# A change to a kernel

A Trainium2 kernel in Tile. Each change is traced through the code before it is run; then its result is given, and at the end why.

## The inputs

From the reference program:

~~~python
D_MODEL = 1024
BATCH = 1
SEQ = 512
DEPTH = 2
DEC_BATCH = 1
DEC_SEQ = 256
PAST_LEN = 128
HEAD_DIM = 64
A_WIDTH = D_MODEL // 2
A_HEADS = A_WIDTH // HEAD_DIM
B_WIDTH = D_MODEL - A_WIDTH
IN_AB = 3 * A_WIDTH + 3 * B_WIDTH
DILATED_BRANCHES = ((128, 1), (512, 4), (2048, 16))
CONV_WIDTH = 3
ROPE_THETA = 500000.0
ROPE_DIM = HEAD_DIM // 4
RWKV_HEAD = 64
RWKV_HEADS = D_MODEL // RWKV_HEAD
DECAY_LORA = 64
AAA_LORA = 64
GATE_LORA = 128
GN_EPS = 64e-5
N_MEM = 256
CA_HEADS = 4
CA_HEAD_DIM = D_MODEL // CA_HEADS
FF_RAW = -(-8 * D_MODEL // 3)
D_FF = -(-FF_RAW // 256) * 256
N_EVEN = (DEPTH + 1) // 2
N_ODD = DEPTH // 2
RMS_EPS = 1e-6
NEG_INF = -1e30
kernel_name = 'hybrid_dilated_conv_rwkv7_encoder'
~~~

The reference program's inputs, by name, type and shape:

~~~text
x_prompt: float32 [1, 512, 1024]
x_sample: float32 [1, 256, 1024]
mem_prompt: float32 [1, 256, 1024]
mem_sample: float32 [1, 256, 1024]
norm_mix: float32 [2, 1024]
norm_cross: float32 [2, 1024]
norm_mem: float32 [2, 1024]
norm_ffn: float32 [2, 1024]
norm_final: float32 [1024]
ab_w_in: float32 [1, 1024, 3072]
ab_w_out: float32 [1, 1024, 1024]
ab_conv: float32 [1, 3, 512]
rw_mu: float32 [1, 6, 1024]
rw_wr: float32 [1, 1024, 1024]
rw_wk: float32 [1, 1024, 1024]
rw_wv: float32 [1, 1024, 1024]
rw_wo: float32 [1, 1024, 1024]
rw_w0: float32 [1, 2, 1024]
rw_w1: float32 [1, 2, 1024, 64]
rw_w2: float32 [1, 2, 64, 1024]
rw_a0: float32 [1, 2, 1024]
rw_a1: float32 [1, 2, 1024, 64]
rw_a2: float32 [1, 2, 64, 1024]
rw_g1: float32 [1, 1024, 128]
rw_g2: float32 [1, 128, 1024]
rw_kk: float32 [1, 1024]
rw_ka: float32 [1, 1024]
rw_rk: float32 [1, 16, 64]
rw_lnx_w: float32 [1, 1024]
rw_lnx_b: float32 [1, 1024]
ca_wq: float32 [2, 1024, 1024]
ca_wkv: float32 [2, 1024, 2048]
ca_wo: float32 [2, 1024, 1024]
ffn_wgu: float32 [2, 1024, 5632]
ffn_wdown: float32 [2, 2816, 1024]
~~~

## The kernel

This version passes the check below. Parts that the changes do not touch are left out, as marked.

~~~python
from contextlib import ExitStack, contextmanager
import concourse.bass as bass
import concourse.tile as tile
from concourse import mybir
from concourse.masks import make_identity
F32 = mybir.dt.float32
F32R = mybir.dt.float32r
I32 = mybir.dt.int32
AF = mybir.ActivationFunctionType
OP = mybir.AluOpType
AX = mybir.AxisListType
PSUM = bass.MemoryType.PSUM
D = 1024
KT = 8
SP, SS = 512, 256
T = SP + SS
SEQS = ((0, SP), (SP, T))
# ... lines 18 to 20 left out
class Net:
# ... lines 22 to 41 left out
    def dense(self):
        with ExitStack() as c:
# ... lines 44 to 50 left out
            yield
    @contextmanager
    def phase(self, name="ph"):
        with self.tc.tile_pool(name=name, bufs=1, reuse_waits="tile") as p:
            old, self.ph = getattr(self, "ph", None), p
            yield p
            self.ph = old
    def consts(self):
        nc, a = self.nc, self.a
        self.ident = self.cst.tile([128, 128], F32, name="ident")
        make_identity(nc, self.ident)
# ... lines 62 to 77 left out
        for t0 in range(0, n_rows, 128):
            n = min(128, n_rows - t0)
            stage = self.tp.tile([128, 128], F32, name="pstage", bufs=1)
            for i, rr in enumerate(rows):
                if rr is None:
# ... lines 83 to 88 left out
                flat = bass.AP(tensor=f.tensor, offset=f.offset + (lo - i) * 128, ap=[[128, hi - lo], [1, 128]])
                nc.sync.dma_start(stage[lo - t0:hi - t0, :], flat)
            ps = self.psm.tile([128, 128], F32, name="sm")
            nc.tensor.transpose(ps[:, :n], stage[:n, :], self.ident[:n, :n])
# ... lines 93 to 96 left out
    def load_x(self, srcs):
        nc = self.nc
        for src, (s0, s1) in zip(srcs, SEQS):
            for t0 in range(s0, s1, 128):
                st = self.ph.tile([128, D], F32, name="xstage", bufs=3)
                nc.sync.dma_start(st, src[t0 - s0:t0 - s0 + 128, :])
                for h in range(2):
                    ps = self.psm.tile([128, 4, 128], F32, name="sm")
                    for i in range(4):
                        nc.tensor.transpose(ps[:, i, :], st[:, (4 * h + i) * 128:(4 * h + i + 1) * 128], self.ident)
                    for i in range(4):
                        nc.any.tensor_copy(self.x[4 * h + i][:, t0:t0 + 128], ps[:, i, :])
    def rsqrt(self, v, n, eps, scale):
        nc = self.nc
        w = self.tp.tile([128, 16], F32, name="rs_w")
        nc.vector.tensor_scalar(w[:, :n], v, scale, eps, op0=OP.mult, op1=OP.add)
        return self.rsqrt_of(w, n)
    def rsqrt_of(self, w, n):
# ... lines 115 to 118 left out
        nc.vector.tensor_single_scalar(b[:, :n], w[:, :n].bitcast(I32), 1, op=OP.arith_shift_right)
        nc.vector.tensor_scalar(y[:, :n].bitcast(I32), b[:, :n], -1.0, float(0x5f3759df), op0=OP.mult, op1=OP.add)
        for _ in range(4):
            nc.vector.tensor_mul(t[:, :n], y[:, :n], y[:, :n])
            nc.vector.scalar_tensor_tensor(t[:, :n], t[:, :n], -0.5, w[:, :n], op0=OP.mult, op1=OP.mult)
            nc.vector.scalar_tensor_tensor(y[:, :n], t[:, :n], 1.5, y[:, :n], op0=OP.add, op1=OP.mult)
        return y
    def spread(self, y, n):
        nc = self.nc
        bc = self.big("bc").rearrange("p (t c) -> p t c", t=6)
        nc.vector.tensor_copy(bc[:, :n], y[:, :n].unsqueeze(2).to_broadcast([128, n, 128]))
        ps = self.pmm.tile([128, T], F32, name="mm")
        for t in range(n):
            nc.tensor.transpose(ps[:, t * 128:(t + 1) * 128], bc[:, t, :], self.ident)
        r = self.nrm.tile([128, T], F32, name="rstd", bufs=2)
        nc.scalar.copy(r[:, :n * 128], ps[:, :n * 128])
# ... lines 135 to 137 left out
        ps = self.psm.tile([128, 8], F32, name="sm")
# ... lines 139 to 142 left out
    def split(self, src, g=None, n=T, tag="xs", bufs=16):
# ... lines 144 to 147 left out
        if g is None:
            nc.scalar.copy(hi[:, :n], src)
            nc.vector.tensor_sub(lo[:, :n], src, hi[:, :n].bitcast(F32))
        else:
            nc.scalar.activation(hi[:, :n], src, AF.Copy, scale=g)
            nc.vector.scalar_tensor_tensor(lo[:, :n], src, g, hi[:, :n].bitcast(F32), op0=OP.mult, op1=OP.subtract)
        return hi[:, :n], lo[:, :n]
    def norm_in(self, name, l):
        nc = self.nc
        out, acc = [], None
        for m in range(KT):
            out.append(self.split(self.x[m], self.p(name, l, m)))
            sq = self.big("sq")
            if acc is None:
# ... lines 162 to 167 left out
    def wcols(self, w, r0, nk, c0, n):
# ... lines 169 to 171 left out
        for g0 in range(c0, c0 + n, W):
            g = min(W, c0 + n - g0)
            raw = self.wp.tile([128, nk, W], F32, name="wraw", bufs=2)
            nc.sync.dma_start(raw[:, :, :g], w[r0:r0 + nk * 128, g0:g0 + g].rearrange("(k p) c -> p k c", p=128))
            yield from self.wsplit(raw, nk, g, cw)
    def wsplit(self, raw, nk, g, cw):
        nc = self.nc
        for j in range(0, g, cw):
# ... lines 180 to 182 left out
            nc.scalar.copy(hi[:, :, :m], raw[:, :, j:j + m])
            nc.vector.tensor_sub(lo[:, :, :m], raw[:, :, j:j + m], hi[:, :, :m].bitcast(F32))
            for i in range(0, m, 128):
                yield hi[:, :, i:i + 128], lo[:, :, i:i + 128]
    def mm(self, ps, w, xs, start=True, stop=True, seqs=SEQS):
        nc = self.nc
        hi, lo = w
        n = len(xs)
        for k in range(n):
            xh, xl = xs[k]
            wh, wl = hi[:, k, :], lo[:, k, :]
            for s0, s1 in seqs:
                nc.tensor.matmul(ps[:, s0:s1], lhsT=wh, rhs=xh[:, s0:s1], start=start and k == 0, stop=False)
                nc.tensor.matmul(ps[:, s0:s1], lhsT=wh, rhs=xl[:, s0:s1], start=False, stop=False)
                nc.tensor.matmul(ps[:, s0:s1], lhsT=wl, rhs=xh[:, s0:s1], start=False, stop=stop and k == n - 1)
    def ffn(self, l):
# ... lines 199 to 201 left out
        for h0, h1 in ((0, 8), (8, 16), (16, 22)):
            hid = []
            for j in range(h0, h1, 2):
                wg = self.wcols(gu, 0, 8, j * 128, 256)
                wu = self.wcols(gu, 0, 8, DFF + j * 128, 256)
                for i in range(2):
                    pg = self.pmm.tile([128, T], F32, name="mm")
                    self.mm(pg, next(wg), xs)
                    g = self.big("g")
                    nc.vector.tensor_mul(g, pg, rstd)
                    th = self.big("th")
                    nc.scalar.activation(th, g, AF.Tanh, scale=0.5)
                    pu = self.pmm.tile([128, T], F32, name="mm")
                    self.mm(pu, next(wu), xs)
                    u = self.big("u")
                    nc.vector.scalar_tensor_tensor(u, pu, 0.5, rstd, op0=OP.mult, op1=OP.mult)
                    nc.vector.tensor_mul(u, u, g)
                    nc.vector.scalar_tensor_tensor(u, th, 1.0, u, op0=OP.add, op1=OP.mult)
                    hid.append(self.split(u, tag="hid", bufs=16))
            for m, w in enumerate(self.wcols(dn, h0 * 128, h1 - h0, 0, D)):
                ps = self.pmm.tile([128, T], F32, name="mm")
                self.mm(ps, w, hid)
                nc.vector.tensor_add(self.x[m], self.x[m], ps)
    def mem_kv(self, l):
# ... lines 226 to 228 left out
        for t in range(4):
            st.append(self.mst.tile([128, D], F32, name="mst", bufs=4))
# ... lines 231 to 237 left out
        for m in range(KT):
            ps = self.psm.tile([128, 512], F32, name="sm")
            for t in range(4):
                nc.tensor.transpose(ps[:, t * 128:(t + 1) * 128], st[t][:, m * 128:(m + 1) * 128], self.ident)
            ms.append(self.split(ps, self.p("norm_mem", l, m), 512))
        K = self.kv.tile([128, KT, 512], F32, name="K")
        V = self.kv.tile([128, 4, D], F32, name="V")
        for m, w in enumerate(self.wcols(a["ca_wkv"][l], 0, 8, 0, 2 * D)):
            ps = self.pmm.tile([128, T], F32, name="mm")
            self.mm(ps, w, ms, seqs=((0, 512),))
            if m < KT:
                nc.scalar.copy(K[:, m, :], ps[:, :512])
# ... lines 250 to 252 left out
            nc.scalar.copy(v, ps[:, :512])
            p2 = self.psm.tile([128, 4, 128], F32, name="sm")
            for t in range(4):
                nc.tensor.transpose(p2[:, t, :], v[:, t * 128:(t + 1) * 128], self.ident)
            nc.vector.tensor_copy(V[:, :, m * 128:(m + 1) * 128], p2)
        return K, V
    def ca(self, l, kv):
# ... lines 260 to 263 left out
        for h in range(4):
            q = []
            for i in range(2):
                ps = self.pmm.tile([128, T], F32, name="mm")
                self.mm(ps, next(wq), xs)
                q.append(self.ph.tile([128, T], F32, name="q", bufs=3))
                nc.vector.tensor_mul(q[i], ps, rstd)
            pT = self.ph.tile([128, 2, T], F32, name="pT", bufs=1)
            for t2 in range(3):
# ... lines 273 to 280 left out
                nc.vector.reduce_max(mx, ps, axis=AX.X, negate=True)
# ... lines 282 to 284 left out
                for i in range(2):
                    nc.scalar.activation(p[:, i], ps[:, i], AF.Exp, bias=mx[:, i:i + 1], scale=1.0 / 16,
# ... lines 287 to 291 left out
                for i in range(2):
                    for f in range(2):
                        nc.tensor.transpose(p2[:, f, i, :], p[:, i, f * 128:(f + 1) * 128], self.ident)
                nc.scalar.copy(pT[:, :, t2 * 256:(t2 + 1) * 256], p2.rearrange("p f i t -> p f (i t)"))
            o = []
            for c in range(2):
                ps = self.pmm.tile([128, T], F32, name="mm")
                for s, (s0, s1) in enumerate(SEQS):
                    for f in range(2):
                        nc.tensor.matmul(ps[:, s0:s1], lhsT=V[:, 2 * s + f, (2 * h + c) * 128:(2 * h + c + 1) * 128],
                                         rhs=pT[:, f, s0:s1], start=f == 0, stop=f == 1)
                o.append(self.split(ps, tag="o", bufs=4))
            for m, w in enumerate(self.wcols(a["ca_wo"][l], h * 256, 2, 0, D)):
                ps = self.pmm.tile([128, T], F32, name="mm")
                self.mm(ps, w, o)
                nc.vector.tensor_add(self.x[m], self.x[m], ps)
    def mixer0_tables(self, pool):
# ... lines 309 to 312 left out
        for i in range(2):
            for s0, s1 in SEQS:
                nc.sync.dma_start(self.rot[i][:, s0:s1], a["rot"][i, :, :s1 - s0])
        self.cnt = pool.tile([128, NS], BF, name="cnt")
        self.mask = pool.tile([128, NS], BF, name="mask")
        ph = self.ph
# ... lines 319 to 323 left out
        nc.gpsimd.iota(d, pattern=[[1, NS]], base=-384, channel_multiplier=-1)
        nc.vector.tensor_copy(df, d)
        for i, (win, dil) in enumerate(((128, 1), (512, 4), (2048, 16))):
            nc.vector.tensor_scalar(g, df, float(win // 2), None, op0=OP.is_le)
            nc.vector.tensor_scalar(f, df, float(-(win // 2)), None, op0=OP.is_ge)
            nc.vector.tensor_mul(f, f, g)
            if dil > 1:
                nc.vector.tensor_single_scalar(b, d, dil - 1, op=OP.bitwise_and)
                nc.vector.tensor_copy(g, b)
                nc.vector.tensor_scalar(g, g, 0.0, None, op0=OP.is_equal)
# ... lines 334 to 338 left out
        nc.vector.tensor_scalar(self.mask, self.cnt, 0.0, -1e30, op0=OP.is_equal, op1=OP.mult)
    def mixer0(self):
# ... lines 341 to 345 left out
        def proj(col, scale=1.0, tag="t", bufs=6):
            ps = self.pmm.tile([128, T], F32, name="mm")
            self.mm(ps, next(self.wcols(w_in, 0, 8, col, 128)), xs)
            z = self.big("z") if tag == "t" else self.ph.tile([128, T], F32, name="z", tag=tag, bufs=bufs)
            nc.vector.scalar_tensor_tensor(z, ps, scale, rstd, op0=OP.mult, op1=OP.mult)
# ... lines 351 to 358 left out
        for p in range(4):
# ... lines 360 to 363 left out
            for h in range(2):
                ps = self.psm.tile([128, 3, 128], F32, name="sm")
                for i in range(3):
                    nc.tensor.transpose(ps[:, i, :], v[:, (3 * h + i) * 128:(3 * h + i + 1) * 128], self.ident)
                nc.scalar.copy(V[:, 3 * h:3 * h + 3, :], ps)
            py = self.pmm.tile([128, T], F32, name="mm")
            for h in range(2):
                hs = slice(64 * h, 64 * h + 64)
                pts = [self.ph.tile([128, 4, 512], F32, name="pT0", bufs=1), self.ph.tile([128, 2, 256], F32, name="pT1", bufs=1)]
                for s, (s0, s1) in enumerate(SEQS):
                    n = s1 - s0
                    pT = pts[s]
                    for t in range(n // 128):
                        off = 384 - 128 * t
                        ps = self.psm.tile([128, 512], F32, name="sm")
                        nc.tensor.matmul(ps[:, :n], lhsT=q[hs, s0 + t * 128:s0 + t * 128 + 128], rhs=k[hs, s0:s1],
# ... lines 380 to 382 left out
                        nc.vector.tensor_tensor_reduce(e[:, :n], ps[:, :n], mask[:, off:off + n], -1.0, 3e38,
                                                       OP.add, OP.min, mx)
                        nc.scalar.activation(e[:, :n], e[:, :n], AF.Exp, bias=mx, scale=-1.0)
                        den = self.tp.tile([128, 1], F32, name="den0")
                        nc.vector.tensor_tensor_reduce(e[:, :n], e[:, :n], cnt[:, off:off + n], 1.0, 0.0,
                                                       OP.mult, OP.add, den)
# ... lines 389 to 391 left out
                        for i in range(n // 128):
                            nc.tensor.transpose(p2[:, i, :], e[:, i * 128:(i + 1) * 128], self.ident)
                        nc.scalar.copy(pT[:, :, t * 128:(t + 1) * 128], p2[:, :n // 128])
                    for i in range(n // 128):
                        nc.tensor.matmul(py[hs, s0:s1], lhsT=V[:, s0 // 128 + i, hs], rhs=pT[:, i, :],
                                         start=i == 0, stop=i == n // 128 - 1)
            ya = self.split(py, tag="y", bufs=8)
            cg = proj(2048 + p * 128)
            h = proj(2560 + p * 128)
            U = self.ph.tile([128, T + 4], F32, name="U")
            yb = proj(1536 + p * 128)
            for i, (s0, s1) in enumerate(SEQS):
                o = 1 + 2 * i
                nc.gpsimd.memset(U[:, s0 + o - 1:s0 + o], 0.0)
                nc.gpsimd.memset(U[:, s1 + o:s1 + o + 1], 0.0)
                nc.vector.tensor_mul(U[:, s0 + o:s1 + o], cg[:, s0:s1], h[:, s0:s1])
                nc.vector.tensor_scalar_mul(h[:, s0:s1], U[:, s0 + o:s1 + o], self.cw(1, p))
                nc.vector.scalar_tensor_tensor(h[:, s0:s1], U[:, s0 + o - 1:s1 + o - 1], self.cw(0, p), h[:, s0:s1],
                                               op0=OP.mult, op1=OP.add)
                nc.vector.scalar_tensor_tensor(h[:, s0:s1], U[:, s0 + o + 1:s1 + o + 1], self.cw(2, p), h[:, s0:s1],
                                               op0=OP.mult, op1=OP.add)
            nc.vector.tensor_mul(h, h, yb)
            ybs = self.split(h, tag="y", bufs=8)
            wa = self.wcols(w_out, p * 128, 1, 0, D)
            wb = self.wcols(w_out, 512 + p * 128, 1, 0, D)
            for m in range(KT):
                ps = self.pmm.tile([128, T], F32, name="mm")
                self.mm(ps, next(wa), [ya], stop=False)
                self.mm(ps, next(wb), [ybs], start=False)
                nc.vector.tensor_add(self.x[m], self.x[m], ps)
    def cw(self, j, p):
        c = self.col["ab_conv"] + 4 * j + p
        return self.par[:, c:c + 1]
    def mixer1_tables(self, c):
        nc = self.nc
        v = c.tile([128, 128], F32, name="cmp")
        nc.gpsimd.iota(v, pattern=[[1, 128]], base=0, channel_multiplier=-1, allow_small_or_imprecise_dtypes=True)
        tri = c.tile([128, 2, 128], F32, name="tri")
        for d in range(2):
            for r in range(2):
                for q in range(2):
                    strict = q == d
                    nc.vector.tensor_scalar(tri[64 * r:64 * r + 64, d, 64 * q:64 * q + 64],
                                            v[64 * r:64 * r + 64, 64 * q:64 * q + 64],
                                            float(64 * (q - r) + strict), None, op0=OP.is_ge)
        self.blk = c.tile([128, 128], F32, name="blk")
# ... lines 438 to 451 stand in the diff
        k0 = self.col["rw_ka"]
        self.ka = c.tile([128, 2, 8], F32, name="ka2")
        nc.vector.tensor_scalar(self.ka[:, 0, :], self.par[:, k0:k0 + 8], 0.5, None, op0=OP.mult)
        nc.vector.tensor_scalar(self.ka[:, 1, :], self.par[:, k0:k0 + 8], -0.5, 1.0, op0=OP.mult, op1=OP.add)
        self.half = c.tile([128, 4, 8], F32, name="half")
        for i, nm in enumerate(("rw_w0", "rw_a0")):
            k0 = self.col[nm]
            nc.vector.tensor_scalar(self.half[:, 2 * i:2 * i + 2, :].rearrange("p a b -> p (a b)"),
                                    self.par[:, k0:k0 + 16], 0.5, None, op0=OP.mult)
    def mixer1_proj(self, dram, lora):
        nc, a = self.nc, self.a
        acc = None
        xsave = []
        for m in range(KT):
            sq = self.big("sq")
            xsave.append(dram.tile([128, T], F32, name=f"xsave{m}"))
            nc.sync.dma_start(xsave[m], self.x[m])
            if acc is None:
                acc = self.nrm.tile([128, T], F32, name="acc", bufs=1)
                nc.scalar.activation(acc, self.x[m], AF.Square)
            else:
                nc.scalar.activation(sq, self.x[m], AF.Square)
                nc.vector.tensor_add(acc, acc, sq)
        rstd = self.rstd(acc)
        xn = []
        for m in range(KT):
            z = self.ph.tile([128, T + 4], F32, name=f"xn{m}")
            xn.append(z)
            for i, (s0, s1) in enumerate(SEQS):
                o = 1 + 2 * i
                nc.gpsimd.memset(z[:, s0 + o - 1:s0 + o], 0.0)
                nc.gpsimd.memset(z[:, s1 + o:s1 + o + 1], 0.0)
                n = z[:, s0 + o:s1 + o]
                nc.vector.scalar_tensor_tensor(n, self.x[m][:, s0:s1], self.p("norm_mix", 1, m), rstd[:, s0:s1],
                                               op0=OP.mult, op1=OP.mult)
                xx = self.x[m][:, s0:s1]
                nc.gpsimd.tensor_add(xx, z[:, s0 + o - 1:s1 + o - 1], z[:, s0 + o + 1:s1 + o + 1])
                nc.vector.scalar_tensor_tensor(xx, xx, 0.5, n, op0=OP.mult, op1=OP.subtract)
        def mixed(i):
            out = []
            for m in range(KT):
                t = self.big("xi")
                for j, (s0, s1) in enumerate(SEQS):
                    o = 1 + 2 * j
                    nc.vector.scalar_tensor_tensor(t[:, s0:s1], self.x[m][:, s0:s1], self.p("rw_mu", i, m),
                                                   xn[m][:, s0 + o:s1 + o], op0=OP.mult, op1=OP.add)
                out.append(self.split(t))
            return out
        def first(w, i):
# ... lines 501 to 506 left out
            ps = self.pmm.tile([128, T], F32, name="mm")
            self.mm(ps, next(self.wsplit(raw, KT, 128, 128)), mixed(i))
            return ps
        L = [lora.tile([128, T], F32, name=f"l{n}") for n in "wag"]
        nc.scalar.activation(L[2], first(a["rw_g1"][0], 5), AF.Tanh, scale=0.5)
        nc.vector.tensor_scalar(L[2], L[2], 0.5, 0.5, op0=OP.mult, op1=OP.add)
        nc.scalar.activation(L[0], first(a["rw_w1"][0], 1), AF.Tanh)
        nc.scalar.copy(L[1], first(a["rw_a1"][0], 4))
        rkv = {}
        for n, i, w in (("v", 3, "rw_wv"), ("k", 2, "rw_wk"), ("r", 0, "rw_wr")):
            xs = mixed(i)
            for m, wc in enumerate(self.wcols(a[w][0], 0, 8, 0, D)):
                ps = self.pmm.tile([128, T], F32, name="mm")
                self.mm(ps, wc, xs)
                t = self.big("pt")
                nc.scalar.copy(t, ps)
# ... lines 523 to 525 left out
    def head_rsqrt(self, sq, eps, scale, clamp=None):
        nc = self.nc
        ps = self.pe.tile([128, 6, 2], F32, name="e")
        for t in range(6):
            nc.tensor.matmul(ps[:, t, :], lhsT=sq[:, t * 128:(t + 1) * 128], rhs=self.blk[:, 0:128:64],
                             start=True, stop=True)
        w = self.tp.tile([128, 16], F32, name="rs_w")
        f = ps.rearrange("p t h -> p (t h)")
        if clamp is None:
            nc.vector.tensor_scalar(w[:, :12], f, scale, eps, op0=OP.mult, op1=OP.add)
        else:
            nc.vector.tensor_scalar(w[:, :12], f, clamp, None, op0=OP.max)
        y = self.rsqrt_of(w, 12)
        bc = self.big("bc2").rearrange("p (t h c) -> p t h c", t=6, h=2)
        nc.gpsimd.tensor_copy(bc, y[:, :12].rearrange("p (t h) -> p t h", h=2).unsqueeze(3).to_broadcast([128, 6, 2, 64]))
        for i in range(2):
            out = self.pe.tile([128, 384], F32, name="e")
            for t in range(3):
                nc.tensor.transpose(out[:, t * 128:(t + 1) * 128], bc[:, 3 * i + t].rearrange("p h c -> p (h c)"), self.ident)
            yield slice(384 * i, 384 * i + 384), out
    def mixer1_scan(self, L, rkv, zs, bvs):
        nc, a, ph = self.nc, self.a, self.ph
        KAPPA = 0.6065306597126334
        NC_ = 12
        self.bigs = ph, 7
        t6 = self.big
        c12 = lambda t: t.rearrange("p (c t) -> p c t", c=NC_)
        flat = lambda t: t.rearrange("p a t -> p (a t)")
        lohi = [slice(0, 64), slice(64, 128)]
        halves = [slice(0, 384), slice(384, 768)]
# ... lines 556 to 566 stand in the diff
                ps = self.pe.tile([128, 384], F32, name="e")
                nc.tensor.matmul(ps, lhsT=lhsT, rhs=rhs[:, c], start=True, stop=True)
                yield c, ps
        def prep(p, o):
            io = {}
            for n in ("k", "r", "v"):
                io[n] = ph.tile([128, T], F32, name="io" + n, bufs=1)
                nc.sync.dma_start(io[n], rkv[n, p])
            k, r, v = io["k"], io["r"], io["v"]
            w2 = ph.tile([128, 2, 128], F32, name="w2r", bufs=2)
            cs = slice(128 * p, 128 * p + 128)
            for i, n in enumerate(("rw_w2", "rw_a2")):
                for d in range(2):
                    nc.sync.dma_start(w2[64 * d:64 * d + 64, i, :], a[n][0, d][:, cs])
            kk = t6("kk")
            nc.scalar.activation(kk, k, AF.Copy, scale=self.p("rw_kk", 0, p))
# ... lines 583 to 589 stand in the diff
            ks = None
            def second(i, d):
                rows = lohi[d]
                th = t6("th")
                for c, ps in wide(w2[rows, i, :], L[i][rows]):
                    to = th[:, ::-1][:, c] if d else th[:, c]
                    src = ps
                    if d:
                        to = th[:, T - c.stop:T - c.start][:, ::-1]
                    nc.scalar.activation(to, src, AF.Tanh, scale=0.5, bias=self.half[:, 2 * i + d, p:p + 1])
                return th
            for d in range(2):
                rv = (lambda t: t[:, ::-1]) if d else (lambda t: t)
                sg = second(0, d)
                nc.scalar.activation(sg, sg, AF.Copy, scale=0.5, bias=0.5)
                cu = t6("cu")
                nc.vector.tensor_tensor_scan(cu, self.head0.rearrange("p c t -> p (c t)"), sg, 0.0, OP.mult, OP.add)
                yield
                E = ph.tile([128, NC_ * 65], F32, name="E", tag="t", bufs=7).rearrange("p (c t) -> p c t", c=NC_)
                nc.gpsimd.memset(E[:, :, 0:1], 1.0)
# ... lines 610 to 627 stand in the diff
                nc.vector.scalar_tensor_tensor(ka, th, 1.0, rv(nkk), op0=OP.add, op1=OP.mult)
                nc.vector.scalar_tensor_tensor(bk[:, :, d, :], c12(ka), -0.5, c12(Ei), op0=OP.mult, op1=OP.mult)
                nc.scalar.activation(th, th, AF.Identity, scale=self.ka[:, 0, p:p + 1], bias=self.ka[:, 1, p:p + 1])
                yield
                nc.gpsimd.tensor_mul(th, th, rv(k))
                nc.vector.tensor_mul(bk[:, :, 1 - d, :], c12(th), c12(Ei))
                if d == 0:
                    ks = th
                else:
                    nc.gpsimd.tensor_add(ks, ks, th[:, ::-1])
                BK.append(bk)
                yield
            nc.gpsimd.tensor_mul(ks, ks, r)
            rk = self.tp.tile([128, 128], F32, name="rk")
            nc.vector.tensor_scalar_mul(rk, self.blk, self.p("rw_rk", 0, p))
            bv = t6("bv")
            for c, ps in wide(rk, ks):
# ... lines 645 to 671 stand in the diff
            tmp = ph.tile([128, 256], F32, name="lt2", bufs=1)
            yield
            for j in range(1, 31):
                n = 31 - j
                m = tmp[:, :n * j].rearrange("p (i c) -> p i c", c=j)
                nc.vector.tensor_mul(m, ln[:, j + 1:, j:j + 1].to_broadcast([128, n, j]), ln[:, j:j + 1, 0:j].to_broadcast([128, n, j]))
                nc.vector.tensor_add(ln[:, j + 1:, 0:j], ln[:, j + 1:, 0:j], m)
                if j % 2:
                    yield
            nc.vector.memset(ln.rearrange("p i j -> p (i j)")[:, 0:1024:33], 1.0)
            X1 = o["X1"] = ph.tile([128, 32, 32], F32, name="X1", bufs=1)
            nc.vector.transpose(XL.rearrange("p u i -> p i u"), ln)
# ... lines 684 to 690 stand in the diff
            Y = ln[:, 0:24, :]
            for hf in range(2):
                ps = self.pe.tile([128, 12, 32], F32, name="e")
# ... lines 694 to 700 stand in the diff
                    nc.scalar.copy(Y[quart(d, 1), 12 * hf:12 * hf + 12], ps[quart(d, 1)])
                yield
            for hf in range(2):
                ps = self.pe.tile([128, 12, 32], F32, name="e")
                for u in range(12):
                    for d in range(2):
                        nc.tensor.matmul(ps[quart(d, 0), u, :], lhsT=Y[quart(d, 1), 12 * hf + u, :],
                                         rhs=XL[quart(d, 1), 12 * hf + u, :], start=True, stop=True,
                                         tile_position=(64 * d + 32, 64 * d))
                for d in range(2):
# ... lines 711 to 826 stand in the diff
            nc.sync.dma_start(bv, bvs[p])
            g2 = ph.tile([128, 128], F32, name="g2", bufs=2)
            nc.sync.dma_start(g2, a["rw_g2"][0][:, 128 * p:128 * p + 128])
            for c, ps in wide(self.blk, y):
                nc.vector.scalar_tensor_tensor(y[:, c], ps, -1.0 / 64, y[:, c], op0=OP.mult, op1=OP.add)
            sq = t6("ysq")
            nc.scalar.activation(sq, y, AF.Square)
            yield
            for c, rn in self.head_rsqrt(sq, 64e-5, 1.0 / 64):
                nc.vector.tensor_mul(y[:, c], y[:, c], rn)
            nc.scalar.activation(y, y, AF.Identity, scale=self.p("rw_lnx_w", 0, p), bias=self.p("rw_lnx_b", 0, p))
            nc.gpsimd.tensor_add(y, y, bv)
            yield
            for c, ps in wide(g2, L[2]):
                nc.vector.tensor_mul(y[:, c], y[:, c], ps)
            nc.sync.dma_start(zs[p], y)
            yield
        st = [{} for _ in range(KT)]
        weave(prep(0, st[0]))
        weave(inverse(0, st[0]))
        weave(merge(0, st[0]), prep(1, st[1]))
        for p in range(KT):
            more = [inverse(p + 1, st[p + 1])] if p + 1 < KT else []
            weave(scan(p, st[p]), *more)
            more = [merge(p + 1, st[p + 1])] if p + 1 < KT else []
            if p + 2 < KT:
                more.append(prep(p + 2, st[p + 2]))
            weave(tail(p, st[p]), *more)
    def mixer1_out(self, xsave, zs):
        nc = self.nc
        z = []
        for m in range(KT):
            t = self.big("zt")
            nc.sync.dma_start(t, zs[m])
            z.append(self.split(t))
        for m in range(KT):
            nc.sync.dma_start(self.x[m], xsave[m])
        for m, w in enumerate(self.wcols(self.a["rw_wo"][0], 0, 8, 0, D)):
            ps = self.pmm.tile([128, T], F32, name="mm")
            self.mm(ps, w, z)
            nc.vector.tensor_add(self.x[m], self.x[m], ps)
    def mixer1(self):
        tc = self.tc
        with tc.tile_pool(name="spill", bufs=1, space=bass.MemoryType.DRAM) as dram:
            zs = [dram.tile([128, T], F32, name=f"zs{m}") for m in range(KT)]
            bvs = [dram.tile([128, T], F32, name=f"bvs{m}") for m in range(KT)]
            with tc.tile_pool(name="lora", bufs=1) as lora:
                self.mixer1_tables(lora)
                with self.dense(), self.phase():
                    xsave, L, rkv = self.mixer1_proj(dram, lora)
# ... lines 877 to 883 stand in the diff
            with self.dense():
                self.mixer1_out(xsave, zs)
    def final_norm(self):
        nc = self.nc
        acc = self.nrm.tile([128, T], F32, name="acc", bufs=1)
        for m in range(KT):
            if m == 0:
                nc.scalar.activation(acc, self.x[m], AF.Square)
            else:
                sq = self.big("sq")
                nc.scalar.activation(sq, self.x[m], AF.Square)
                nc.vector.tensor_add(acc, acc, sq)
        rstd = self.rstd(acc)
        for m in range(KT):
            nc.vector.scalar_tensor_tensor(self.x[m], self.x[m], self.p("norm_final", 0, m), rstd, op0=OP.mult, op1=OP.mult)
    def store_x(self, outs):
        nc = self.nc
        for out, (s0, s1) in zip(outs, SEQS):
            for t0 in range(s0, s1, 128):
                st = self.ph.tile([128, D], F32, name="xstage", bufs=3)
                for h in range(2):
                    ps = self.psm.tile([128, 4, 128], F32, name="sm")
                    for i in range(4):
                        nc.tensor.transpose(ps[:, i, :], self.x[4 * h + i][:, t0:t0 + 128], self.ident)
                    nc.any.tensor_copy(st[:, h * 512:(h + 1) * 512], ps)
                nc.sync.dma_start(out[t0 - s0:t0 - s0 + 128, :], st)
def weave(*parts):
    parts = list(parts)
    while parts:
        parts = [g for g in parts if next(g, True) is None]
# ... lines 914 to 951 left out
def kernel(**inputs):
# ... lines 953 to 962 left out
    ys = [nc.dram_tensor(f"out_{i}_dram", (1, n, D), F32, kind="ExternalOutput").ap() for i, n in enumerate((SP, SS))]
# ... lines 964 to 967 left out
~~~

## The check

Each version is built for the chip and then run in the instruction-level simulator with its race detector on. The run must end, and the outputs must be finite and agree with the reference within bounds. A version can fail by a data race, a semaphore race, a deadlock, NaN or inf, wrong values, a read of memory that it has not written, or a refusal by the build. The simulator fills memory that was never written with NaN and refuses most reads of bytes that still belong to an earlier tile. Tile gives a tile its slot at its first write; tiles of one tag take their slots in the order in which the code first writes them, while other ready work may be reordered; a deadlock over slots is found when the kernel is built.

## Change 1, to the kernel above

~~~diff
--- before.py
+++ after.py
@@ -438,14 +438,10 @@
         nc.vector.memset(self.blk, 0.0)
         for h in range(2):
             nc.vector.memset(self.blk[64 * h:64 * h + 64, 64 * h:64 * h + 64], 1.0)
-        self.tri_a = c.tile([128, 2, 64], F32, name="tri_a")
-        self.tri_r = c.tile([128, 2, 64], F32, name="tri_r")
-        nc.vector.tensor_copy(self.tri_a[:, 0, :], tri[:, 0, 0:64])
-        nc.vector.tensor_copy(self.tri_a[:, 1, :], tri[:, 1, 64:128])
-        nc.vector.tensor_copy(self.tri_r[:, 0, :], tri[:, 0, 64:128])
-        nc.vector.tensor_copy(self.tri_r[:, 1, ::-1], tri[:, 1, 0:64])
-        self.eye2 = c.tile([128, 64], F32, name="eye2")
-        nc.vector.tensor_add(self.eye2, self.ident[:, 0:64], self.ident[:, 64:128])
+        self.tri = c.tile([128, 2, 128], F32, name="tri2")
+        nc.vector.tensor_copy(self.tri[:, 0, :], tri[:, 0, :])
+        nc.vector.tensor_copy(self.tri[:, 1, 64:128], tri[:, 1, 64:128])
+        nc.vector.tensor_copy(self.tri[:, 1, 0:64][:, ::-1], tri[:, 1, 0:64])
         self.head0 = c.tile([128, 12, 64], mybir.dt.bfloat16, name="head0")
         nc.vector.memset(self.head0, 1.0)
         nc.vector.memset(self.head0[:, :, 0:1], 0.0)
@@ -556,11 +552,13 @@
         quart = lambda d, i: slice(64 * d + 32 * i, 64 * d + 32 * i + 32)
         steps = [(s, s + 4) if s < 8 else (s, s - 8) for s in range(NC_)]
         groups = [(8, 9), (10, 11), (0, 1), (2, 3), (4, 5), (6, 7)]
-        SA, SR = (1, 2), (3, 0)
         X = ph.tile([128, 24, 64], F32, name="Xinv")
         XL = ph.tile([128, 32, 32], F32, name="XL")
         nc.vector.memset(XL, 0.0)
         nc.vector.memset(X, 0.0)
+        S_ = [ph.tile([128, 2, 128], F32, name=f"S{i}") for i in range(4)]
+        for S in S_:
+            nc.vector.memset(S, 0.0)
         bank = lambda: self.pe.tile([128, 512], F32, name="e")
         def wide(lhsT, rhs):
             for c in halves:
@@ -583,7 +581,7 @@
             sq = t6("kksq")
             nc.scalar.activation(sq, kk, AF.Square)
             yield
-            AR = ph.tile([128, NC_, 4, 64], F32, name="AR", bufs=2)
+            AR = []
             BK = []
             dec = ph.tile([128, 2, NC_], F32, name="dec", bufs=2)
             o.update(AR=AR, BK=BK, dec=dec)
@@ -610,18 +608,19 @@
                 nc.scalar.activation(E[:, :, 1:65], c12(cu), AF.Exp, scale=-KAPPA)
                 Ei = cu
                 nc.scalar.activation(Ei, cu, AF.Exp, scale=KAPPA)
-                nc.gpsimd.tensor_copy(dec[:, d, :], E[:, :, 64])
+                for c0, c1, s0 in ((4, 12, 0), (0, 4, 8)) if d else ((0, 12, 0),):
+                    nc.gpsimd.tensor_copy(dec[:, d, s0:s0 + c1 - c0], E[:, c0:c1, 64])
                 if d == 0:
                     nkk = kk
                     for c, rn in self.head_rsqrt(sq, 0.0, 1.0, 1e-24):
                         nc.vector.scalar_tensor_tensor(nkk[:, c], kk[:, c], -1.0, rn, op0=OP.mult, op1=OP.mult)
                 yield
                 bk = ph.tile([128, NC_, 2, 64], F32, name=f"bk{d}", bufs=2)
-                for c0, c1, s0 in ((4, 12, 0), (0, 4, 8)) if d else ((0, 12, 0),):
-                    n = slice(s0, s0 + c1 - c0)
-                    nc.gpsimd.tensor_mul(AR[:, n, SA[d], :], c12(rv(nkk))[:, c0:c1], E[:, c0:c1, 0:64])
-                    to = AR[:, n, SR[d], :]
-                    nc.gpsimd.tensor_mul(to[:, :, ::-1] if d else to, c12(rv(r))[:, c0:c1], E[:, c0:c1, 1:65])
+                ar = ph.tile([128, NC_, 2, 64], F32, name=f"ar{d}", bufs=2)
+                AR.append(ar)
+                nc.gpsimd.tensor_mul(ar[:, :, d, :], c12(rv(nkk)), E[:, :, 0:64])
+                to = ar[:, :, 1 - d, :]
+                nc.gpsimd.tensor_mul(to[:, :, ::-1] if d else to, c12(rv(r)), E[:, :, 1:65])
                 th = second(1, d)
                 yield
                 ka = t6("kka")
@@ -645,27 +644,30 @@
                 nc.vector.tensor_mul(bv[:, c], ps, v[:, c])
             nc.sync.dma_start(bvs[p], bv)
             yield
-        def within(o, g, slot, tri, out):
-            for h in range(2):
-                ps = self.pg.tile([128, 2, 2, 64], F32, name=f"g{h}")
-                for j, s in enumerate(g):
-                    for d in range(2):
-                        c = steps[s][d]
-                        nc.tensor.matmul(ps[:, j, d, :], lhsT=flat(o["BK"][d][lohi[h], c]), rhs=o["AR"][lohi[h], s, slot[d], :],
-                                         start=True, stop=True)
-                nc.vector.tensor_mul(out[:, :, h], ps, tri.unsqueeze(1).to_broadcast([128, 2, 2, 64]))
         def inverse(p, o):
-            o["Ga"] = []
+            o["G"] = []
+            AR, BK = o["AR"], o["BK"]
             for i, g in enumerate(groups):
-                ga = ph.tile([128, 2, 2, 2, 64], F32, name="Ga", bufs=12)
-                within(o, g, SA, self.tri_a, ga)
-                o["Ga"].append(ga)
+                gt = ph.tile([128, 2, 2, 2, 128], F32, name="G", bufs=12)
+                for h in range(2):
+                    ps = self.pg.tile([128, 2, 2, 128], F32, name=f"g{h}")
+                    for j, s in enumerate(g):
+                        for d in range(2):
+                            c = steps[s][d]
+                            nc.tensor.matmul(ps[:, j, d, :], lhsT=flat(BK[d][lohi[h], c]), rhs=flat(AR[d][lohi[h], c]),
+                                             start=True, stop=True)
+                    nc.vector.tensor_mul(gt[:, :, h], ps, self.tri.unsqueeze(1).to_broadcast([128, 2, 2, 128]))
+                o["G"].append(gt)
                 for q in range(4):
                     d, f = q // 2, (q % 2) * 32
                     qs = slice(32 * q, 32 * q + 32)
                     nc.scalar.copy(XL[qs, 4 * i:4 * i + 4, :].rearrange("p (s h) i -> p s h i", h=2),
-                                   ga[qs, :, :, d, f:f + 32])
+                                   gt[qs, :, :, d, 64 * d + f:64 * d + f + 32])
                 yield
+            for d in range(2):
+                for c0, c1, s0 in ((4, 12, 0), (0, 4, 8)) if d else ((0, 12, 0),):
+                    f = BK[d][:, c0:c1].rearrange("p c a t -> p c (a t)")
+                    nc.gpsimd.tensor_mul(f, f, o["dec"][:, d, s0:s0 + c1 - c0].unsqueeze(2).to_broadcast([128, c1 - c0, 128]))
             ln = ph.tile([128, 32, 32], F32, name="lane", bufs=1)
             o["ln"] = ln
             nc.vector.transpose(ln, XL.rearrange("p u i -> p i u"))
@@ -684,7 +686,7 @@
             nc.vector.transpose(X1.rearrange("p u j -> p j u"), ln.rearrange("p i j -> p j i"))
             yield
         def merge(p, o):
-            ln, X1, Ga = o["ln"], o["X1"], o["Ga"]
+            ln, X1, G = o["ln"], o["X1"], o["G"]
             for q in range(4):
                 qs, f = slice(32 * q, 32 * q + 32), (q % 2) * 32
                 nc.scalar.copy(X[qs, :, f:f + 32], XL[qs, 0:24, :])
@@ -694,7 +696,7 @@
                 for u in range(12):
                     i, j, h = 3 * hf + u // 4, u // 2 % 2, u % 2
                     for d in range(2):
-                        nc.tensor.matmul(ps[quart(d, 1), u, :], lhsT=Ga[i][quart(d, 0), j, h, d, 32:64],
+                        nc.tensor.matmul(ps[quart(d, 1), u, :], lhsT=G[i][quart(d, 0), j, h, d, quart(d, 1)],
                                          rhs=X1[quart(d, 0), 12 * hf + u, :], start=True, stop=True,
                                          tile_position=(64 * d, 64 * d + 32))
                 for d in range(2):
@@ -711,116 +713,95 @@
                     nc.scalar.copy(X[quart(d, 0), 12 * hf:12 * hf + 12, 32:64], ps[quart(d, 0)])
                 yield
         def scan(p, o):
-            AR, BK, dec, Ga = o["AR"], o["BK"], o["dec"], o["Ga"]
+            AR, BK, dec, G = o["AR"], o["BK"], o["dec"], o["G"]
             v2 = ph.tile([128, NC_, 2, 64], F32, name="v2", bufs=1)
             v = v2[:, :, 1, :]
             nc.sync.dma_start(v, c12(rkv["v", p]))
             nc.scalar.copy(v2[:, 0:8, 0, :], v[:, 0:8, :][:, ::-1, ::-1])
             nc.scalar.copy(v2[:, 8:12, 0, :], v[:, 8:12, :][:, ::-1, ::-1])
             y = o["y"] = t6("y")
-            S0 = None
-            ybank = None
-            for i, g in enumerate(groups):
-                ga = Ga[i]
-                s0 = g[0]
-                first, lastg = s0 in (0, 8), s0 in (6, 10)
-                gr = ph.tile([128, 2, 2, 2, 64], F32, name="Gr", bufs=3)
-                within(o, g, SR, self.tri_r, gr)
+            def mm(o, lhsT, rhs, start=False):
+                nc.tensor.matmul(o, lhsT=lhsT, rhs=rhs, start=start, stop=False, skip_group_check=True)
+            def ahead(i):
+                g = groups[i]
                 uv = ph.tile([128, 2, 2, 128], F32, name="uv", bufs=3)
                 ps = self.pe.tile([128, 2, 128], F32, name="e")
                 for j, s in enumerate(g):
                     nc.tensor.transpose(ps[:, j, :], flat(v2[:, s]), self.ident)
                 for d in range(2):
                     nc.scalar.copy(uv[lohi[1 - d], :, d, :], ps[lohi[1 - d]])
-                bt = ph.tile([128, 2, 2, 128], F32, name="BT", bufs=2)
+                bt = ph.tile([128, 2, 2, 128], F32, name="BT", bufs=3)
                 ps = self.pe.tile([128, 2, 2, 128], F32, name="e")
                 for j, s in enumerate(g):
                     for d in range(2):
                         nc.tensor.transpose(ps[:, j, d, :], flat(BK[d][:, steps[s][d]]), self.ident)
                 nc.scalar.copy(bt, ps)
-                yield
-                ps = self.pe.tile([128, 2, 2, 128], F32, name="e")
+                return uv, bt
+            nxt = ahead(0)
+            yield
+            for i, g in enumerate(groups):
+                uv, bt = nxt
+                base = 8 if g[0] >= 8 else 0
                 for j, s in enumerate(g):
-                    nc.tensor.transpose(ps[:, j, 0, :], flat(AR[:, s, 1:3]), self.ident)
-                for j in range(2):
+                    first, last = s in (0, 8), s in (7, 11)
+                    cd = steps[s]
+                    if first:
+                        ybank = self.py.tile([128, 512], F32, name="y")
+                        fresh = [True, True]
+                    C = self.pc.tile([128, 384], F32, name="C")
+                    P, U, Z = C[:, 0:128], C[:, 128:256], C[:, 256:384].rearrange("p (d v) -> p d v", d=2)
                     for h in range(2):
                         for d in range(2):
-                            nc.tensor.matmul(ps[lohi[d], j, 1, lohi[h]], lhsT=ga[lohi[1 - d], j, h, d, :],
-                                             rhs=uv[lohi[1 - d], j, d, lohi[h]], start=True, stop=True)
-                ra = ph.tile([128, 2, 2, 128], F32, name="RA", bufs=2)
-                nc.scalar.copy(ra, ps)
-                yield
-                ps = self.pe.tile([128, 2, 2, 128], F32, name="e")
-                for j in range(2):
+                            mm(P[lohi[d], lohi[h]], G[i][lohi[1 - d], j, h, d, lohi[d]], uv[lohi[1 - d], j, d, lohi[h]], h == 0)
+                    if not first:
+                        for d in range(2):
+                            mm(P[lohi[d]], AR[d][:, cd[d], d, :], S0[:, d, :])
+                    R = ph.tile([128, 128], F32, name="R", bufs=2)
+                    nc.scalar.copy(R, P)
                     for h in range(2):
                         for d in range(2):
-                            nc.tensor.matmul(ps[lohi[d], j, :, lohi[h]], lhsT=X[lohi[d], 4 * i + 2 * j + h, :],
-                                             rhs=ra[lohi[d], j, :, lohi[h]], start=True, stop=True)
-                xa = ph.tile([128, 2, 128], F32, name="Xa", bufs=2)
-                nc.scalar.copy(xa, ps[:, :, 0, :])
-                for d in range(2):
-                    nc.vector.tensor_copy(uv[lohi[d], :, d, :], ps[lohi[d], :, 1, :])
-                yield
-                tq = []
-                for d in range(2):
-                    ps = self.pe.tile([128, 2, 2, 64], F32, name="e")
-                    for j in range(2):
-                        for h in range(2):
-                            nc.tensor.matmul(ps[lohi[h], 0, j, :], lhsT=xa[lohi[d], j, lohi[h]], rhs=bt[lohi[d], j, d, lohi[h]],
-                                             start=True, stop=True)
-                            nc.tensor.matmul(ps[lohi[h], 1, j, :], lhsT=xa[lohi[d], j, lohi[h]], rhs=gr[lohi[d], j, h, d, :],
-                                             start=True, stop=True)
-                    t = ph.tile([128, 2, 2, 64], F32, name="TQ", bufs=4)
-                    nc.vector.tensor_add(t[:, 0], ps[:, 0], self.eye2.unsqueeze(1).to_broadcast([128, 2, 64]))
-                    nc.vector.tensor_add(t[:, 1], ps[:, 1], AR[:, s0:s0 + 2, SR[d], :])
-                    tq.append(t)
-                yield
-                z = self.pz.tile([128, 2, 2, 64], F32, name="z")
-                if ybank is None:
-                    ybank = self.py.tile([128, 512], F32, name="y")
-                    ynew = [True, True]
-                base = 8 if s0 >= 8 else 0
-                for j, s in enumerate(g):
-                    end = lastg and j == 1
-                    if not end:
+                            mm(U[lohi[d], lohi[h]], X[lohi[d], 4 * i + 2 * j + h, :], R[lohi[d], lohi[h]])
+                    nc.scalar.copy(uv[lohi[0], j, 0, :], U[lohi[0]])
+                    nc.vector.tensor_copy(uv[lohi[1], j, 1, :], U[lohi[1]])
+                    yield
+                    if not last:
                         for d in range(2):
                             for h in range(2):
-                                nc.tensor.matmul(z[lohi[h], j, d, :], lhsT=bt[:, j, d, lohi[h]], rhs=uv[:, j, d, lohi[h]],
-                                                 start=j == 0 and d == 0, stop=False, skip_group_check=True)
+                                mm(Z[lohi[h], d, :], bt[:, j, d, lohi[h]], uv[:, j, d, lohi[h]])
+                        S1 = S_[s % 4]
+                        for h in range(2):
+                            to = S1[lohi[h], :, lohi[h]]
+                            if first:
+                                nc.vector.tensor_copy(to, Z[lohi[h]])
+                            else:
+                                nc.vector.tensor_add(to, Z[lohi[h]], Sd[lohi[h]])
                     for d in range(2):
-                        n = s if d == 0 else 11 - steps[s][1]
+                        n = s if d == 0 else 11 - cd[1]
                         cols = slice(64 * (n - base), 64 * (n - base) + 64)
                         for h in range(2):
-                            nc.tensor.matmul(ybank[lohi[h], cols], lhsT=uv[:, j, d, lohi[h]], rhs=gr[:, j, h, d, :],
-                                             start=ynew[h], stop=False, skip_group_check=True)
-                            ynew[h] = False
-                for j, s in enumerate(g):
-                    end = lastg and j == 1
-                    if first and j == 0:
-                        S0 = None
-                    if S0 is not None:
-                        if not end:
-                            for d in range(2):
-                                for h in range(2):
-                                    nc.tensor.matmul(z[lohi[h], j, d, :], lhsT=tq[d][lohi[h], 0, j, :], rhs=S0[lohi[h], d, :],
-                                                     start=False, stop=False, skip_group_check=True)
+                            mm(ybank[lohi[h], cols], uv[:, j, d, lohi[h]], G[i][:, j, h, d, lohi[1 - d]], fresh[h])
+                            fresh[h] = False
+                    if not first:
                         for d in range(2):
-                            n = s if d == 0 else 11 - steps[s][1]
+                            n = s if d == 0 else 11 - cd[1]
                             cols = slice(64 * (n - base), 64 * (n - base) + 64)
                             for h in range(2):
-                                nc.tensor.matmul(ybank[lohi[h], cols], lhsT=S0[lohi[h], d, :], rhs=tq[d][lohi[h], 1, j, :],
-                                                 start=False, stop=False, skip_group_check=True)
-                    if not end:
-                        S0 = ph.tile([128, 2, 64], F32, name="S", bufs=4)
-                        nc.scalar.activation(S0[:, 0, :], z[:, j, 0, :], AF.Copy, scale=dec[:, 0, steps[s][0]:steps[s][0] + 1])
-                        nc.vector.tensor_scalar_mul(S0[:, 1, :], z[:, j, 1, :], dec[:, 1, steps[s][1]:steps[s][1] + 1])
+                                mm(ybank[lohi[h], cols], S0[:, d, lohi[h]], AR[d][:, cd[d], 1 - d, :])
+                    if not last:
+                        S0 = S1
+                        if s not in (6, 10):
+                            Sd = ph.tile([128, 2, 64], F32, name="Sd", bufs=2)
+                            for h in range(2):
+                                nc.gpsimd.tensor_mul(Sd[lohi[h]], S0[lohi[h], :, lohi[h]],
+                                                     dec[lohi[h], :, s + 1:s + 2].to_broadcast([64, 2, 64]))
+                    if j == 0 and i + 1 < len(groups):
+                        nxt = ahead(i + 1)
                     yield
-                if lastg:
-                    if base:
-                        nc.scalar.copy(y[:, 512:768], ybank[:, 0:256])
-                    else:
-                        nc.scalar.copy(y[:, 0:512], ybank)
-                    ybank = None
+                    if last:
+                        if base:
+                            nc.scalar.copy(y[:, 512:768], ybank[:, 0:256])
+                        else:
+                            nc.scalar.copy(y[:, 0:512], ybank)
         def tail(p, o):
             y = o["y"]
             bv = t6("bv2")
@@ -877,7 +858,7 @@
                 self.close_x()
                 with ExitStack() as c:
                     pool = lambda name, bufs: c.enter_context(tc.tile_pool(name=name, bufs=bufs, space=PSUM, reuse_waits="tile"))
-                    self.pe, self.pg, self.pz, self.py = pool("pe", 4), pool("pgp", 1), pool("pz", 1), pool("py", 1)
+                    self.pe, self.pg, self.pc, self.py = pool("pe", 3), pool("pgp", 1), pool("pc", 2), pool("py", 1)
                     with self.phase():
                         self.mixer1_scan(L, rkv, zs, bvs)
                 self.open_x()
~~~

### Trace

1. The diff, in order.
   - Tables: `tri_a`, `tri_r`, `eye2` become `self.tri` [128,2,128].
   - Scan start: `SA`, `SR` go; four persistent `S_` tiles are zeroed.
   - prep: `AR` becomes a list of `ar0`, `ar1`; `dec` is indexed by step.
   - inverse: tag `G` holds both halves; `BK` is then scaled in place by `dec`.
   - merge: new `G` index.
   - scan: rewritten step by step, with PSUM tile `C`, SBUF tiles `R` and `Sd`, and `ahead`.
   - Pools: pe 3, pgp 1, pc 2, py 1.

2. PSUM banks. `g0` and `g1` are 2·2·128·4 = 2048 B, one bank each, so pgp takes 2. pe takes 3, pc takes 2 (`C` is 1536 B, padded) and py 1. That makes 8 of 8 banks.

3. Does SBUF still fit? Bytes per partition in the phase pool:
   - Xinv 6144, XL 4096, S_ 4096, tag t 7·3120 = 21840, io 9216, w2r 2048.
   - ar 4·6144 = 24576, bk 24576, dec 192, G 12·4096 = 49152.
   - lane 4096, lt2 1024, X1 4096, v2 6144, uv 6144, BT 6144, R 1024, Sd 1024, g2 1024.
   - The sum is 176656.

   The lora pool adds about 14000 (L 9216, head0 1536, tri and tri2 2048, cmp and blk 1024, small ones), giving about 190.7 thousand. The Trainium skill's SBUF page gives about 208 KiB usable, or 212992. Their full declarations are left out; visible ones such as ident (512) and rk (512 a slot) fit.

4. Do the halves of `ar` match the mask and the readers? `ar[:, :, d, :]` holds the A part and `ar[:, :, 1 - d, :]` the R part. For d=0, A is in product columns 0:64 and R in 64:128; for d=1, R is in 0:64 and A in 64:128. `self.tri[:, 0, :]` covers A then R. `self.tri[:, 1, 64:128]` equals the old `tri_a[1]`, and `[:, 1, 0:64][:, ::-1]` writes the reversed mask that `tri_r[1]` held. R for d=1 is still stored through `to[:, :, ::-1]`. XL reads `64 * d + f`, inside A; merge reads `quart(d, 1)` = 64d+32..64d+64, the old A columns 32:64. P uses `lohi[d]` (A), y uses `lohi[1 - d]` (R). All agree, and all four quarters of `self.tri` are written.

5. Step and chunk indices. For d=1, s=0 has c=4, s=7 has c=11, s=8 has c=0, s=11 has c=3. The copy with `(4, 12, 0), (0, 4, 8)` puts E of chunks 4..11 at dec steps 0..7 and chunks 0..3 at 8..11. In-place scaling pairs `BK[d][:, c0:c1]` with `dec[:, d, s0:...]`, the same pairing. `AR[d]` is now chunk-indexed and read at `cd[d]`. Consistent.

6. Is `BK` scaled before a reader that needs it unscaled? All six groups issue their G matmuls in `inverse` before the scaling. The only later reader is `ahead`, and scan(p) is traced after inverse(p) has finished. Tile tracks the write-after-read and read-after-write pairs. GpSimd operands are all SBUF. Weaving scan(p) with inverse(p+1) touches another `bk` slot; prep(p+2) takes scan(p)'s slots only in tail(p), after its last reads.

7. Recurrence. The old form was S = dec·(S0 + Z). The new `BK` already carries dec of its own step, so Z is scaled, and `Sd` = S0·dec[s+1] is made at step s for step s+1. Thus S1 = dec·Z_old + dec·S0, the same state.
   - s=8: first, S1 = Z, Sd with dec 9.
   - s=9 uses it; s=10 uses that from 9 and skips making one; s=11 is last and needs none.
   - s=0 is first; s=5 makes Sd for 6; 6 skips; 7 is last.

   No unset `Sd` or `S0` is read.

8. Off-diagonal blocks of `S_`. `S0[:, d, :]` is read with K=128 and 128 columns, so blocks outside `[lohi[h], :, lohi[h]]` are read. They were zeroed by the memset and no write touches them. Reuse `S_[s % 4]` at s=4 overwrites step 0's diagonal only; its readers ran at steps 0 and 1 and Tile orders the reuse.

9. Written bits in `C`. P's h=0 matmuls have start on quadrants of d=0, then of d=1. Each clears the whole bank on its own 64 partitions, as the skill's PSUM page says, so neither harms the other. h=1 writes columns 64:128 with clear bits: overwrite. AR·S0 adds over set bits in 0:128. U (128:256) and Z (256:384) meet clear bits and overwrite; every element of each is named once. Stale data of an older `C` is therefore never added. Could Z, written by quadrants of h while U was by d, inherit a set bit? The columns differ, so no.

10. Can row tiles collide in `C`? The d=0 matmul of P reads rows 64-127 and writes partitions 0-63; d=1 reads rows 0-63 and writes 64-127. The quadrants are disjoint. U uses row tile d in the quadrants where P used 1-d, but U needs `R`, copied from P after its completion. In pg, the h=0 and h=1 row tiles have separate tiles. ACT and DVE reads of U are on separate quadrants, and Tile serializes this same-bank pair of two engines besides.

11. `ybank`. `fresh[h]` is used once per h, at d=0 of s=8 or s=0. s=0,d=1 gives n=7, columns 448:512; s=8,d=1 gives n=11, columns 192:256. Later contributions add. The copy after the yield at s=11 precedes the allocation for s=0 in code, so py's single slot is released. The s=7 copy runs when `weave` resumes the generator once more.

12. uv and slots. `ahead` writes `uv[lohi[1 - d], :, d, :]`; the U copies write `uv[lohi[0], j, 0]` and `uv[lohi[1], j, 1]`, filling both halves before Z and y read them. At j=0 `ahead(i + 1)` makes two uv and two bt live, under bufs 3. G needs six for p and six for p+1: 12. Every pe tile is evacuated before a further one in its chain is needed beyond two, so no slot cycle appears.

13. DVE operands: `tensor_add(to, Z[...], Sd[...])` has one PSUM input, and the G product has `ps` alone in PSUM. Shapes are [64,2,64] and [128,2,2,128]. The scaling product E_end·exp(+) stays at most about 1, so range is safe.

14. Weighing: no step ended in a fault. The riskiest new access is the PSUM tile `C`, with P, U and Z under one start; it is closed by `h == 0` clearing the bank on each quadrant pair before U and Z write. Remaining doubt lies in the unprinted pool sizes and builder checks. The forecast is that the version passes.

Verdict before the run: it passes the check (chance of passing: 86 in 100).

### Result

The version passed the check.

## Why change 1 passed

A near version failed with a data race:

~~~text
PsumBankConflict: PSUM bank conflict (core 0): PE WRITE(C_12139) and the earlier PE WRITE(C_12139) both use PSUM bank 6, partitions 0-31, and nothing orders them: the earlier instruction is PE instruction #7965 and engine PE is only synchronized with PE instructions through #7947. PSUM collision: two Tensor Engine matmuls from different row tiles (stationary operands at SBUF partitions 64 and 0, tiling mode 64x64) write the same PSUM bank quadrant (partitions 0-63 and 0-63) without ordering. The PE array runs different row tiles of one tiling mode concurrently; on trn2 this is NRT error 1004 (PSUM_COLLISION) at 4 or more fp32 columns per matmul and silently wrong sums at 1-2 columns.
[cut]
~~~

From that version to this one (the hunks that bear on the fault; 3 others are left out):

~~~diff
--- before.py
+++ after.py
@@ -557,4 +557,7 @@
         nc.vector.memset(XL, 0.0)
         nc.vector.memset(X, 0.0)
+        S_ = [ph.tile([128, 2, 128], F32, name=f"S{i}") for i in range(4)]
+        for S in S_:
+            nc.vector.memset(S, 0.0)
         bank = lambda: self.pe.tile([128, 512], F32, name="e")
         def wide(lhsT, rhs):
@@ -747,7 +755,6 @@
                             mm(P[lohi[d], lohi[h]], G[i][lohi[1 - d], j, h, d, lohi[d]], uv[lohi[1 - d], j, d, lohi[h]], h == 0)
                     if not first:
-                        for h in range(2):
-                            for d in range(2):
-                                mm(P[lohi[d], lohi[h]], AR[d][lohi[h], cd[d], d, :], S0[lohi[h], d, :])
+                        for d in range(2):
+                            mm(P[lohi[d]], AR[d][:, cd[d], d, :], S0[:, d, :])
                     R = ph.tile([128, 128], F32, name="R", bufs=2)
                     nc.scalar.copy(R, P)
@@ -762,12 +769,11 @@
                             for h in range(2):
                                 mm(Z[lohi[h], d, :], bt[:, j, d, lohi[h]], uv[:, j, d, lohi[h]])
-                        S1 = ph.tile([128, 2, 64], F32, name="S", bufs=3)
-                        if first:
-                            nc.scalar.activation(S1[:, 0, :], Z[:, 0, :], AF.Copy, scale=dec[:, 0, cd[0]:cd[0] + 1])
-                            nc.vector.tensor_scalar_mul(S1[:, 1, :], Z[:, 1, :], dec[:, 1, cd[1]:cd[1] + 1])
-                        else:
-                            for d in range(2):
-                                nc.vector.scalar_tensor_tensor(S1[:, d, :], Z[:, d, :], dec[:, d, cd[d]:cd[d] + 1], Sd[:, d, :],
-                                                               op0=OP.mult, op1=OP.add)
+                        S1 = S_[s % 4]
+                        for h in range(2):
+                            to = S1[lohi[h], :, lohi[h]]
+                            if first:
+                                nc.vector.tensor_copy(to, Z[lohi[h]])
+                            else:
+                                nc.vector.tensor_add(to, Z[lohi[h]], Sd[lohi[h]])
                     for d in range(2):
                         n = s if d == 0 else 11 - cd[1]
~~~

The easiest place to break is the accumulation into `P`, where matmuls that read different partition halves write one PSUM bank. For d=0, `G[i][lohi[1 - d], ...]` reads rows 64-127 and writes partitions 0-63.

The near version then added `AR[d][lohi[h], cd[d], d, :]` for both h, also into `P[lohi[d], lohi[h]]`. Those 64x64 matmuls use row tile 0 for h=0 and row tile 64 for h=1. Its message names that case: two writes of `C`, stationary operands at partitions 64 and 0, partitions 0-63, nothing ordering them. The pair is likely the two `AR` matmuls, or a `G` matmul and the h=0 one; the message does not say which.

The passing version issues `mm(P[lohi[d]], AR[d][:, cd[d], d, :], S0[:, d, :])`, which contracts over all 128 partitions. It is no longer a 64x64 row tile, and the remaining 64x64 writers of each half of `P` share row tile 1-d.

The sum stays right because `S_` is zeroed and only `S1[lohi[h], :, lohi[h]]` is written, so each head meets zeros from the other.

The deciding rule is in the message and the skill's PSUM page: different row tiles of one tiling mode must not write one bank quadrant unordered. The simulator accepted the mixed modes in `P`; a chip run is not run.

The trace in hindsight. The recount of step 3 gives 176656 again, and the walks of steps 7 and 11 hold. The gap is step 10: it asks whether row tiles collide in `C` but treats only the `G` and `U` matmuls, not the `AR` matmul that accumulates into `P` between them, which is where the near version failed. Step 8 supplies half the reason, the zeroed off-diagonal blocks, without linking it to row tiles. Step 14 accordingly ranks the written bits as the main risk. The pass settles the doubts about space, builder checks and slot cycles for this build. Steps 3 and 14 leaned on unprinted pool declarations, and step 12 gave no full trace of the pe slots.

To carry over. When a change accumulates several partial-partition matmuls into one PSUM tile, list for every matmul the start partition of its stationary operand against the output quadrants, including the ones added between groups already checked.
